# A change to a kernel

A Trainium2 kernel in Tile. Each change is traced through the code before it is run; then its result is given, and at the end why.

## The inputs

From the reference program:

~~~python
D_MODEL = 1024
BATCH = 1
SEQ = 1024
DEPTH = 1
D_FF = 2816
SSM_WIDTH = 512
SSM_GROUP = 16
SSM_GROUPS = SSM_WIDTH // SSM_GROUP
SSM_STATE = 64
DT_MIN = 1e-3
DT_MAX = 1e-1
ATT_HEADS = 8
ATT_HEAD_DIM = 64
ATT_WIDTH = ATT_HEADS * ATT_HEAD_DIM
GRID_W = 64
WIN_H = 8
WIN_W = 16
IN_COLS = SSM_WIDTH + 3 * ATT_WIDTH + 2 * D_MODEL
SPLITS = (SSM_WIDTH,
          SSM_WIDTH + ATT_WIDTH,
          SSM_WIDTH + 2 * ATT_WIDTH,
          SSM_WIDTH + 3 * ATT_WIDTH,
          SSM_WIDTH + 3 * ATT_WIDTH + D_MODEL)
EPS = 1e-6
NEG_INF = -1e30
kernel_name = "hybrid_s5_natten_macaron_encoder"
~~~

The reference program's inputs, by name, type and shape:

~~~text
x: float32 [1, 1024, 1024]
ffn1_norm: float32 [1, 1024]
ffn1_w_gate: float32 [1, 1024, 2816]
ffn1_w_up: float32 [1, 1024, 2816]
ffn1_w_down: float32 [1, 2816, 1024]
mix_norm: float32 [1, 1024]
w_in: float32 [1, 1024, 4096]
ssm_a_re_fwd: float32 [1, 32, 64]
ssm_a_im_fwd: float32 [1, 32, 64]
ssm_log_dt_fwd: float32 [1, 32]
ssm_b_re_fwd: float32 [1, 32, 64, 16]
ssm_b_im_fwd: float32 [1, 32, 64, 16]
ssm_c_re_fwd: float32 [1, 32, 16, 64]
ssm_c_im_fwd: float32 [1, 32, 16, 64]
ssm_a_re_bwd: float32 [1, 32, 64]
ssm_a_im_bwd: float32 [1, 32, 64]
ssm_log_dt_bwd: float32 [1, 32]
ssm_b_re_bwd: float32 [1, 32, 64, 16]
ssm_b_im_bwd: float32 [1, 32, 64, 16]
ssm_c_re_bwd: float32 [1, 32, 16, 64]
ssm_c_im_bwd: float32 [1, 32, 16, 64]
ssm_d: float32 [1, 512]
ssm_w_glu: float32 [1, 512, 512]
ssm_b_glu: float32 [1, 512]
att_rpb: float32 [1, 8, 15, 31]
w_branch_ssm: float32 [1, 512, 1024]
w_branch_att: float32 [1, 512, 1024]
w_out: float32 [1, 1024, 1024]
ffn2_norm: float32 [1, 1024]
ffn2_w_gate: float32 [1, 1024, 2816]
ffn2_w_up: float32 [1, 1024, 2816]
ffn2_w_down: float32 [1, 2816, 1024]
final_norm: float32 [1024]
~~~

## The kernel

This version passes the check below. Parts that the changes do not touch are left out, as marked.

~~~python
import itertools
import math
import concourse.bass as bass
import concourse.tile as tile
from concourse import mybir
F32 = mybir.dt.float32
F32R = mybir.dt.float32r
I32 = mybir.dt.int32
AF = mybir.ActivationFunctionType
ALU = mybir.AluOpType
PSUM = bass.MemoryType.PSUM
DRAM = bass.MemoryType.DRAM
P = 128
KD = 8
NT = 1024
HALF = 512
NF = 22
BLOCKS = [2, 2, 3, 3, 3, 3, 3, 3]
EPS = 1e-6
BIG = 1e30
G1, GM, G2, GF, DS, BG = 0, 8, 16, 24, 32, 36
NVEC = 40
WHOLE = slice(0, HALF)
NG = 32
NB = 16
RL = 240
PACE = 6
PHASE = 0
FILL = (36, 6, 6)
RATE = (0, 2, 4, 4, 4, 2)
FETCH = 17
GLU = 22
LATE = 29
GELU = (12, 8)
LEAD = (40,110)
def hs(half):
    return slice(half * HALF, half * HALF + HALF)
class Weights:
    def __init__(self, nc, pool):
        self.nc, self.pool = nc, pool
        self.units, self.loaded, self.split, self.at = [], 0, 0, 0
        self.raw, self.parts = {}, {}
    def plan(self, src):
        self.units.append(src)
    def load(self, upto):
        while self.loaded < min(upto, len(self.units)):
            src = self.units[self.loaded]
            n = src.shape[1]
            raw = self.pool.tile([P, 1024], F32, tag="wr", name="wr", bufs=3)
            if len(src.shape) == 3:
                n *= src.shape[2]
                self.nc.sync.dma_start(out=raw[:, :n].rearrange("p (d c) -> p d c", d=src.shape[1]), in_=src)
            else:
                self.nc.sync.dma_start(out=raw[:, :n], in_=src)
            self.raw[self.loaded] = (raw, n)
            self.loaded += 1
    def _split(self, upto):
        nc = self.nc
        while self.split < min(upto, len(self.units)):
            self.load(self.split + 1)
            raw, n = self.raw.pop(self.split)
            hi = self.pool.tile([P, 1024], F32R, tag="wh", name="wh", bufs=4)
            lo = self.pool.tile([P, 1024], F32R, tag="wl", name="wl", bufs=4)
            cuts = [0, P, n] if self.split < 2 else [0, n]
            for a, b in zip(cuts, cuts[1:]):
                nc.scalar.copy(hi[:, a:b], raw[:, a:b])
                nc.vector.tensor_tensor(
                    out=lo[:, a:b], in0=raw[:, a:b], in1=hi[:, a:b].bitcast(F32), op=ALU.subtract
                )
            self.parts[self.split] = (hi, lo)
            self.split += 1
            self.load(self.split + 3)
    def next(self, ahead=2):
        self._split(self.at + 1 + ahead)
        got = self.parts.pop(self.at)
        self.at += 1
        return got
class Body:
    def __init__(self, nc, tc, a, out, dbg=None):
        self.nc, self.tc, self.a, self.out, self.dbg = nc, tc, a, out, dbg or {}
    def mm(self, out, lhsT, rhs, start=True, stop=True):
        self.nc.tensor.matmul(out, lhsT, rhs, start=start, stop=stop)
    def bank(self, name="ps"):
        return self.psum.tile([P, HALF], F32, tag="ps", name=name, bufs=8)
    def pair(self, dt, name, pool=None, tag="b"):
        pool = pool or self.big
        return [pool.tile([P, HALF], dt, tag=tag, name=f"{name}{i}") for i in (0, 1)]
    def square_add(self, st, h, eng=None):
        nc, n = self.nc, h.shape[1]
        if "acc" not in st:
            st["acc"] = self.const.tile([P, HALF], F32, tag="acc", name="acc", bufs=2)
            nc.scalar.activation(out=st["acc"][:, :n], in_=h, func=AF.Square)
        else:
            sq = self.const.tile([P, HALF], F32, tag="sq", name="sq", bufs=2)
            nc.scalar.activation(out=sq[:, :n], in_=h, func=AF.Square)
            acc = st["acc"][:, :n]
            (eng or nc.gpsimd).tensor_tensor(out=acc, in0=acc, in1=sq[:, :n], op=ALU.add)
    def rsqrt(self, y, ps, t, m):
        nc = self.nc
        nc.scalar.activation(out=t, in_=ps, func=AF.Sqrt, bias=self.eps[:, 0:1])
        nc.vector.tensor_scalar(out=m, in0=ps, scalar1=EPS, scalar2=None, op0=ALU.add)
        nc.vector.reciprocal(y, t)
        nc.vector.tensor_tensor(out=t, in0=y, in1=y, op=ALU.mult)
        nc.vector.scalar_tensor_tensor(out=t, in0=t, scalar=-0.5, in1=m, op0=ALU.mult, op1=ALU.mult)
        nc.vector.scalar_tensor_tensor(out=y, in0=t, scalar=1.5, in1=y, op0=ALU.add, op1=ALU.mult)
    def rstd(self, st, half, then=None, n=HALF, keep=True):
        nc = self.nc
        ps, m = self.bank(), n // P
        for t in range(m):
            self.mm(ps[:, 2 * t : 2 * t + 2], st["acc"][:, t * P : t * P + P], self.ones[:, 0:2])
        new = lambda x: self.const.tile([P, 8], F32, tag=x, name=x, bufs=2)
        y = self.rt[half] = new("rt")
        self.rsqrt(y[:, : 2 * m], ps[:, : 2 * m], new("rtt")[:, : 2 * m], new("rtm")[:, : 2 * m])
        diag = self.const.tile([P, HALF], F32, tag="sq", name="diag", bufs=2)
        for t in range(m):
            nc.vector.tensor_scalar(
                out=diag[:, t * P : t * P + P], in0=self.ident, scalar1=y[:, 2 * t : 2 * t + 1], scalar2=float(NT),
                op0=ALU.mult, op1=ALU.mult,
            )
        def spread():
            ps = self.bank()
            self.mm(ps[:, :n], self.ones, diag[:, :n])
            if keep:
                self.rs[half] = self.const.tile([P, HALF], F32, tag="rs", name="rs", bufs=2)
                nc.scalar.copy(self.rs[half][:, :n], ps[:, :n])
            if then:
                then(self.rs[half] if keep else ps)
        self.defer(1, spread)
    def enter(self, h, k, half, gcol, u, pool, tag):
        nc = self.nc
        n = 16 if tag == "act" else None
        hi = pool.tile([P, HALF], F32R, tag=tag, name="uh", bufs=n)
        lo = pool.tile([P, HALF], F32R, tag=tag, name="ul", bufs=n)
        g = self.vecs[:, gcol + k : gcol + k + 1]
        nc.scalar.activation(out=hi, in_=h[k][half], func=AF.Copy, scale=g)
        nc.vector.scalar_tensor_tensor(
            out=lo, in0=h[k][half], scalar=g, in1=hi.bitcast(F32), op0=ALU.mult, op1=ALU.subtract
        )
        u[0][k][half], u[1][k][half] = hi, lo
    def new_u(self):
        return [[None, None] for _ in range(KD)], [[None, None] for _ in range(KD)]
    def defer(self, n, fn):
        self.later.append([n, fn])
    def poke(self):
        for item in list(self.later):
            item[0] -= 1
            if item[0] <= 0:
                self.later.remove(item)
                item[1]()
    def split(self, hi, lo, x):
        self.nc.scalar.copy(hi, x)
        self.nc.vector.tensor_tensor(out=lo, in0=x, in1=hi.bitcast(F32), op=ALU.subtract)
    def normed(self, h, gcol, u, place):
        sts = [{}, {}]
        def parts(d, half):
            self.enter(h, d, half, gcol, u, *place[half])
        def done(d, half):
            if half == 0 and d:
                parts(d - 1, 0)
            self.square_add(sts[half], h[d][half])
            if d == KD - 1:
                if half == 0:
                    parts(d, 0)
                else:
                    for k in range(KD):
                        parts(k, 1)
                self.defer(2, lambda: self.rstd(sts[half], half))
        done.sts = sts
        return done
    def passes(self, banks, w, cols, xh, xl, ks, halves=(0, 1), first=True, last=True):
        wh, wl = w
        n = len(ks)
        for part, xs in ((wh, (xh, xl)), (wl, (xh,))):
            for i, k in enumerate(ks):
                for j, x in enumerate(xs):
                    for half in halves:
                        st = first and part is wh and i == 0 and j == 0
                        sp = last and part is wl and i == n - 1
                        self.mm(banks[half], part[:, cols(i)], x[k][half], st, sp)
                        yield
    def run(self, gen):
        for _ in gen:
            pass
    def plan_ffn(self, W, wg, wu, wd):
        f0, pend = 0, []
        for n in BLOCKS:
            for i in range(n):
                W.plan(wg[f0 + i])
                W.plan(wu[f0 + i])
                if i == (f0 == BLOCKS[0]):
                    for src in pend:
                        W.plan(src)
            cols = slice(f0 * 256, (f0 + n) * 256)
            pend = [wd[d][:, cols] for d in range(4)] if n > 1 else [wd[:, :, cols].rearrange("d p c -> p d c")]
            f0 += n
        for src in pend:
            W.plan(src)
    def ffn(self, h, uh, ul, done, side, spans, fresh=False):
        nc, W = self.nc, self.W
        tile_f = {}
        col = lambda i: slice(i * P, i * P + P)
        def evac(f, gate, up, half):
            sg = self.tmp.tile([P, HALF], F32, tag="t1", name="sg", bufs=2)
            a = self.tmp.tile([P, HALF], F32, tag="t2", name="a", bufs=2)
            nc.vector.tensor_tensor(out=sg, in0=gate, in1=self.rs[half], op=ALU.mult)
            nc.scalar.activation(out=sg, in_=sg, func=AF.Silu)
            nc.vector.tensor_tensor(out=a, in0=up, in1=self.rs[half], op=ALU.mult)
            nc.vector.tensor_tensor(out=a, in0=a, in1=sg, op=ALU.mult)
            self.split(tile_f[f][0][half], tile_f[f][1][half], a)
        held, ended = [], []
        def settle():
            while held:
                evac(*held.pop(0))
        def gate_up(f):
            tile_f[f] = (self.pair(F32R, "ah"), self.pair(F32R, "al"))
            wg = W.next()
            wu = W.next() if f == 0 and fresh else None
            for halves in ((0,), (1,)) if f < 1 + fresh else ((0, 1),):
                g = {half: self.bank() for half in halves}
                u = None
                if wu and halves == (0,):
                    u = {0: self.bank()}
                    for k in range(KD):
                        for banks, w in ((g, wg), (u, wu)):
                            self.run(self.passes(banks, w, lambda i: col(k), uh, ul, [k], halves, k == 0, k == KD - 1))
                else:
                    self.run(self.passes(g, wg, col, uh, ul, range(KD), halves))
                self.poke()
                if f == 1 and halves == (1,):
                    settle()
                wu = wu or W.next()
                if not u:
                    u = {half: self.bank() for half in halves}
                    self.run(self.passes(u, wu, col, uh, ul, range(KD), halves))
                self.poke()
                held.extend((f, g[half], u[half], half) for half in halves)
            if f == 0 and not fresh:
                while self.later:
                    self.poke()
            if f or not fresh:
                settle()
            side()
        def last_down(f0, n):
            units = []
            for at, (half, sl) in enumerate(spans):
                xh, xl = ([{half: tile_f[f0 + i][j][half][:, sl]} for i in range(n)] for j in (0, 1))
                for dp in range(4):
                    if at == 0:
                        units.append(W.next(min(2, 3 - dp)))
                    while ended:
                        done(*ended.pop(0))
                    parts = (range(n - 1), range(n - 1, n)) if at == dp == 0 else (range(n),)
                    banks = [self.bank()[:, : sl.stop - sl.start] for _ in (0, 1)]
# ... lines 254 to 257 left out
                    for d in (0, 1):
# ... lines 259 to 261 left out
                        ended.append((2 * dp + d, half, sl))
                    if at == len(spans) - 1:
                        W._split(W.at + dp + 1)
                    self.poke()
                    side()
            while ended:
                done(*ended.pop(0))
        def down(f0, n):
            xh = [tile_f[f0 + i][0] for i in range(n)]
            xl = [tile_f[f0 + i][1] for i in range(n)]
            for dp in range(4):
                w = W.next() if n > 1 or dp == 0 else w
                o = 0 if n > 1 else dp * 256
                for d in (0, 1):
# ... lines 276 to 286 left out
        for n in BLOCKS:
            for i in range(n):
                gate_up(f0 + i)
                if i == (f0 == BLOCKS[0]) and prev:
                    down(*prev)
            prev = (f0, n)
            f0 += n
        last_down(*prev)
    def ssm_params(self, pool, keep):
        nc = self.nc
        raw = pool.tile([P, 3, NG], F32, name="sraw")
        nc.sync.dma_start(out=raw, in_=self.a["ssm_p"])
        are, aim, ldt = raw[:, 0, :], raw[:, 1, :], raw[:, 2, :]
        count = [0]
        def new():
            count[0] += 1
            return pool.tile([P, NG], F32, tag="sp", name=f"sp{count[0]}", bufs=14)
        def tt(x, y, op, out=None):
            out = new() if out is None else out
            nc.vector.tensor_tensor(out=out, in0=x, in1=y, op=op)
            return out
        def ts(x, s1, op0, s2=None, op1=None, out=None):
            out = new() if out is None else out
            if op1 is None:
                nc.vector.tensor_scalar(out=out, in0=x, scalar1=s1, scalar2=None, op0=op0)
            else:
                nc.vector.tensor_scalar(out=out, in0=x, scalar1=s1, scalar2=s2, op0=op0, op1=op1)
            return out
        def stt(x, s, y, op0, op1, out=None):
            out = new() if out is None else out
            nc.vector.scalar_tensor_tensor(out=out, in0=x, scalar=s, in1=y, op0=op0, op1=op1)
            return out
        MAGIC = 12582912.0
        def nearest(x, scale):
            n = ts(x, scale, ALU.mult, MAGIC, ALU.add)
            return ts(n, MAGIC, ALU.subtract, out=n)
        def exp(x):
# ... lines 324 to 335 left out
            e = pool.tile([P, NG], I32, tag="se", name="se", bufs=1)
# ... lines 337 to 378 left out
        L = pool.tile([P, 2, 9, NG], F32, name="lpow")
        def cmul(o, x, y, n):
            t = pool.tile([P, 4, NG], F32, tag="sc", name="sc", bufs=2)
            u = pool.tile([P, 4, NG], F32, tag="sc", name="sc", bufs=2)
            t, u = t[:, :n], u[:, :n]
            tt(x[0], y[0], ALU.mult, out=t)
            tt(x[1], y[1], ALU.mult, out=u)
            tt(t, u, ALU.subtract, out=o[0])
            tt(x[0], y[1], ALU.mult, out=t)
            tt(x[1], y[0], ALU.mult, out=u)
            tt(t, u, ALU.add, out=o[1])
        def lam(k, n=1):
            return (L[:, 0, k : k + n, :], L[:, 1, k : k + n, :])
        def wide(k, n):
            return tuple(x.to_broadcast([P, n, NG]) for x in lam(k))
# ... lines 394 to 406 left out
        self.f = keep.tile([P, 2, NG], F32, name="sf")
# ... lines 408 to 410 left out
        tt(ni, are, ALU.mult, out=u)
# ... lines 412 to 415 left out
        self.rho = keep.tile([P, NG], F32, name="rho")
# ... lines 417 to 419 left out
        self.rot = keep.tile([P, 7, 2, NG], F32, name="rot")
# ... lines 421 to 427 left out
        self.PW = keep.tile([P, 2, 8, NG], F32, name="pw")
        self.PO = keep.tile([P, 2, 8, NG], F32, name="po")
# ... lines 430 to 435 left out
    def ssm_k0(self, q):
        nc, pool = self.nc, self.ssm
        gs = slice(8 * q, 8 * q + 8)
        bc = pool.tile([P, 8, 64], F32, name="k0bc", bufs=1)
        nc.sync.dma_start(out=bc, in_=self.a["ssm_bc"][:, gs, :])
        yield
        bb = pool.tile([P, 4, P], F32, name="k0bb", bufs=1)
        t = pool.tile([P, P], F32, tag="lt", name="k0t", bufs=1)
# ... lines 444 to 450 left out
        ps = self.bank()[:, :P]
        self.mm(ps, bb[:, 0], bb[:, 2], True, False)
        self.mm(ps, bb[:, 1], bb[:, 3], False, True)
        o = pool.tile([P, P], F32, name="k0o", bufs=1)
# ... lines 455 to 461 left out
    def bbar(self, ore, oim, bc, gs, t, eng):
        n = bc.shape[1]
        fr = self.f[:, 0, gs].unsqueeze(2).to_broadcast([P, n, 16])
        fi = self.f[:, 1, gs].unsqueeze(2).to_broadcast([P, n, 16])
        br, bi = bc[:, :, 0:16], bc[:, :, 16:32]
        m = lambda o, x, y, op: eng.tensor_tensor(out=o, in0=x, in1=y, op=op)
        m(ore, br, fr, ALU.mult)
        m(t, bi, fi, ALU.mult)
        m(ore, ore, t, ALU.subtract)
        m(oim, bi, fr, ALU.mult)
        m(t, br, fi, ALU.mult)
        m(oim, oim, t, ALU.add)
    def load_bc(self, b):
        self.bc = self.ssm.tile([P, 2, 64], F32, tag="bc", name="bc", bufs=2)
        self.nc.sync.dma_start(out=self.bc, in_=self.a["ssm_bc"][:, 2 * b : 2 * b + 2, :])
    def ssm_prep(self, b):
        nc, pool, st = self.nc, self.ssm, {}
# ... lines 479 to 482 left out
        pad = pool.tile([P, 2, 2, 2, 16], F32, tag="pad", name="pad", bufs=1)
        bb = pool.tile([P, 2, 2, 16], F32, tag="bb", name="bb", bufs=1)
        t = pool.tile([P, 2, 16], F32, tag="bt", name="bt", bufs=1)
# ... lines 486 to 491 left out
        nci = pool.tile([P, 2, 16], F32, tag="nci", name="nci", bufs=1)
# ... lines 493 to 496 left out
        le = pool.tile([P, 2, 2, 8, 16], F32, tag="le", name="le", bufs=1)
        lo = pool.tile([P, 2, 2, 8, 16], F32, tag="lo", name="lo", bufs=4)
# ... lines 499 to 503 left out
        ):
            t = pool.tile([P, 2, 8, 16], F32, tag=tag, name=tag, bufs=1)
# ... lines 506 to 511 left out
        st.update(pad=pad, le=le, lo=lo)
        self.ss[b] = st
    def ssm_table(self, b):
        nc, pool, st = self.nc, self.ssm, self.ss[b]
        m = lambda o, x, y, op: nc.vector.tensor_tensor(out=o, in0=x, in1=y, op=op)
        if b % 2 == 0:
            tab = self.tab = pool.tile([P, 2, 4, P], F32, tag="tab", name="tab", bufs=1)
# ... lines 519 to 521 left out
            for i in range(7):
# ... lines 523 to 525 left out
                y = pool.tile([P, 2, 4, 64], F32, tag="tb", name="ty", bufs=1)[:, :, :, 0:n]
# ... lines 527 to 532 left out
    def ssm_operands(self, b):
        nc, pool, st = self.nc, self.ssm, self.ss[b]
        ps = self.bank()
# ... lines 536 to 539 left out
        let = pool.tile([P, 2, 2, P], F32, tag="let", name="let", bufs=2)
        nc.scalar.copy(let.rearrange("p a b c -> p (a b c)"), ps)
        st["let"] = let
        ps = self.bank()[0:32, 0 : 2 * P]
# ... lines 544 to 552 left out
        o = pool.tile([32, 2, P], F32, tag="ko", name="ko", bufs=1)
# ... lines 554 to 557 left out
    def ssm_loads(self, b):
        nc, pool, st = self.nc, self.ssm, self.ss[b]
        st["m"] = pool.tile([P, 2, P], F32, tag="mm", name="sm", bufs=3)
        st["u"] = pool.tile([P, 2, P], F32, tag="su", name="su", bufs=3)
        nc.sync.dma_start(out=st["u"], in_=self.zs[b])
        for g in (0, 1):
            src = bass.AP(
                tensor=self.rows.tensor, offset=self.rows.offset + (2 * b + g) * 16 * RL, ap=[[16, 8], [RL, 16], [1, P]]
            )
            nc.sync.dma_start(out=st["m"][:, g], in_=src)
    def ssm_enter(self, b):
        nc, pool, st = self.nc, self.ssm, self.ss[b]
        ps = self.bank().rearrange("p (c g j) -> p c g j", c=2, g=2)
        for c in (0, 1):
            for g in (0, 1):
                self.mm(ps[:, c, g], st["let"][:, c, g], st["u"][:, g])
        e = pool.tile([P, 2, 2, P], F32, tag="ev", name="ev", bufs=1)
        nc.scalar.copy(e[0:64], ps[0:64])
        nc.scalar.copy(e[64:128].rearrange("p c g j -> p (c g) j"), ps[64:128].rearrange("p c g j -> p (c g) j")[:, :, ::-1])
        st["e"] = e
    def rotate(self, x, st):
        nc, pool = self.nc, self.ssm
        tab, gs = st["tab"]
        c = tab[:, 0, gs, :].rearrange("p g j -> p (g j)")
        s = tab[:, 1, gs, :].rearrange("p g j -> p (g j)")
        ta = pool.tile([P, 2, 2 * P], F32, tag="ta", name="ta", bufs=1)
        tb = pool.tile([P, 2, 2 * P], F32, tag="tb", name="tb", bufs=1)
        xx = x.rearrange("p c g j -> p c (g j)")
        nc.vector.tensor_tensor(out=ta, in0=xx, in1=c.unsqueeze(1).to_broadcast([P, 2, 2 * P]), op=ALU.mult)
        nc.vector.tensor_tensor(out=tb, in0=xx, in1=s.unsqueeze(1).to_broadcast([P, 2, 2 * P]), op=ALU.mult)
        return ta, tb
    def ssm_scan(self, b):
        nc, pool, st = self.nc, self.ssm, self.ss[b]
        ta, tb = self.rotate(st["e"], st)
        yield
        w = pool.tile([P, 2, 2, P], F32, tag="ev", name="ww", bufs=1)
# ... lines 594 to 614 left out
    def ssm_leave(self, b):
        nc, pool, st = self.nc, self.ssm, self.ss.pop(b)
        ps = self.bank()[:, 0 : 2 * P]
        for g in (0, 1):
# ... lines 619 to 622 left out
        y = pool.tile([P, 2, P], F32, tag="sy", name="sy", bufs=1)
# ... lines 624 to 627 left out
    def ssm_steps(self):
        self.sx = self.ssm.tile([P, 2, 2, P], F32, name="sx", bufs=1)
# ... lines 630 to 633 left out
        for n in range(NB + 4):
# ... lines 635 to 648 left out
            if 0 <= n - 1 < NB:
                self.ssm_operands(n - 1)
            if n == 1 or (n % 4 == 0 and 0 < n < NB):
                next(k0[n // 4])
            yield
            if n < NB:
                self.ssm_prep(n)
            if n % 4 == 2 and n // 4 < 3:
                next(k0[n // 4 + 1])
            if n == 0 or (n % 4 == 3 and n // 4 < 3):
                next(k0[(n + 1) // 4])
            yield
# ... lines 661 to 676 left out
        for i in range(8):
            W.plan(a["w_br"][i])
        for i in range(16):
            W.plan(a["w_out"][i % 8])
    def ssm_inputs(self, u, pool, side):
        nc, W = self.nc, self.W
        col = lambda i: slice(i * P, i * P + P)
        view = lambda x: x.rearrange("p (c s r) -> p c s r", c=4, s=8)
        waiting = []
        def leave(c, banks):
            z = pool.tile([P, NT], F32, tag="z", name="z", bufs=2)
            zv = z.rearrange("p (s r c) -> p c s r", s=8, r=16)
            for half in (0, 1):
                src, rs = view(banks[half]), view(self.rs[half])
                nc.vector.tensor_tensor(
                    out=zv[:, 4 * half : 4 * half + 4], in0=src[:, :, ::-1], in1=rs[:, :, ::-1], op=ALU.mult
                )
            for b in range(4):
                for g in (0, 1):
                    o = 32 * b + 16 * g
                    nc.sync.dma_start(
                        out=self.zs[4 * c + b].rearrange("(s c) g j -> g c s j", s=8)[g],
                        in_=z[o : o + 16].rearrange("p (s j) -> p s j", s=8),
                    )
        for c in range(4):
            w = W.next()
            banks = {}
            for halves in ((0,), (1,)) if c == 0 else ((0, 1),):
                banks.update({half: self.bank() for half in halves})
                self.run(self.passes(banks, w, col, *u, range(KD), halves))
                self.poke()
            waiting.append((c, banks))
            if c:
                while self.later:
                    self.poke()
                while waiting:
                    leave(*waiting.pop(0))
            side()
    def gates(self, u):
        nc, W = self.nc, self.W
        for c in range(16):
            w = W.next()
            banks = [self.bank(), self.bank()]
            yield from self.passes(banks, w, lambda i: slice(i * P, i * P + P), *u, range(KD))
            for half in (0, 1):
                g = self.ssm.tile([P, HALF], F32, tag="g", name="g", bufs=2)
                nc.scalar.copy(g, banks[half])
                nc.sync.dma_start(out=self.gs[c, :, hs(half)], in_=g)
    def values(self, u, V):
        nc, W = self.nc, self.W
        for half in (0, 1):
            banks = [self.bank() for _ in range(4)]
            for q in range(4):
                wh, wl = W.next()
                for part, xs in ((wh, u), (wl, u[:1])):
                    for i in (0, 1):
                        k = 2 * q + i
                        for j, x in enumerate(xs):
                            for t in range(4):
                                self.mm(
                                    banks[t], x[k][half][:, t * P : t * P + P], part[:, i * HALF : i * HALF + HALF],
                                    k == 0 and j == 0 and part is wh, k == KD - 1 and part is wl,
                                )
                                yield
            for t in range(4):
                v = self.big.tile([P, HALF], F32, tag="b", name="V")
                nc.scalar.activation(out=v, in_=banks[t], func=AF.Copy, scale=self.rt[half][:, 2 * t : 2 * t + 1])
                V.append(v)
    def heads(self, u):
        nc, W = self.nc, self.W
        box = {}
        def queries_keys(hp, own, stage):
            got = []
            for which in (0, 1):
                w = W.next()
                banks = [self.bank(), self.bank()]
                if hp == 3 and which:
                    for k in range(KD):
                        yield from self.passes(
                            banks, w, lambda i: slice(k * P, k * P + P), *u, [k], (0, 1), k == 0, k == KD - 1
                        )
                else:
                    yield from self.passes(banks, w, lambda i: slice(i * P, i * P + P), *u, range(KD))
                place = (self.big, "b", None) if own else (self.mix, "qk", 8)
                hi, lo = ([place[0].tile([P, HALF], F32R, tag=place[1], name="qk", bufs=place[2]) for _ in (0, 1)] for _ in (0, 1))
                scale = 1.0 if which else -0.125
                for half in (0, 1):
                    t = stage.tile([P, HALF], F32, tag="st", name="qt", bufs=4)
                    nc.vector.tensor_tensor(out=t, in0=banks[half], in1=self.rs[half], op=ALU.mult)
                    nc.scalar.activation(out=hi[half], in_=t, func=AF.Copy, scale=scale)
                    nc.vector.scalar_tensor_tensor(
                        out=lo[half], in0=t, scalar=scale, in1=hi[half].bitcast(F32), op0=ALU.mult, op1=ALU.subtract
                    )
                got.append((hi, lo))
            box[hp] = got
        return queries_keys, box
    def attend(self, V, queries_keys, box, y, s, at):
        nc, pool = self.nc, self.mix
        bm = self.bm
        def fill(n):
            for _ in range(n):
                if next(filler, "end") == "end" and not jobs and not loaded:
                    next(ahead, None)
        def window(c):
            return max(c - 1, 0), min(c + 1, 7)
        def scores(hp, c):
            (qh, ql), (kh, kl) = box[hp]
            lo, hi = window(c)
            ps = [self.bank(), self.bank()]
            q = slice((c % 4) * P, (c % 4) * P + P)
            for half in (0, 1):
                a, b = max(lo, 4 * half), min(hi, 4 * half + 3)
                kk = slice((a - 4 * half) * P, (b - 4 * half + 1) * P)
                for i, (x, y) in enumerate(((qh, kh), (ql, kh), (qh, kl)) if a <= b else ()):
                    for e in (0, 1):
                        r = slice(64 * e, 64 * e + 64)
                        self.mm(ps[e][:, (a - lo) * P : (b - lo + 1) * P], x[c // 4][r, q], y[half][r, kk], i == 0, i == 2)
            return ps
        def soften(h, c, ps):
            lo, hi = window(c)
            n = (hi - lo + 1) * P
            t = bm[h][0 if 0 < c < 7 else 1]
            f0 = P if c == 0 else 0
            s = pool.tile([P, 384], F32, tag="s", name="s", bufs=6)
            sm = pool.tile([P, 4], F32, tag="sm", name="sm", bufs=6)
            nc.vector.tensor_tensor_reduce(
                out=s[:, :n], in0=ps[:, :n], in1=t[:, f0 : f0 + n], scale=1.0, scalar=3.0e38,
                op0=ALU.add, op1=ALU.min, accum_out=sm[:, 0:1],
            )
            nc.scalar.activation(
                out=s[:, :n], in_=s[:, :n], func=AF.Exp, bias=sm[:, 0:1], scale=-1.0, accum_out=sm[:, 1:2]
            )
            return s, sm
        def normalise(c, got):
            s, sm = got
            lo, hi = window(c)
            n = (hi - lo + 1) * P
            nc.vector.reciprocal(sm[:, 2:3], sm[:, 1:2])
            nc.vector.tensor_scalar(out=s[:, :n], in0=s[:, :n], scalar1=sm[:, 2:3], scalar2=None, op0=ALU.mult)
            return s
        def turn(c, s):
            lo, hi = window(c)
            n = hi - lo + 1
            ps = self.bank()
            for i in range(n):
                nc.tensor.transpose(ps[:, i * P : i * P + P], s[:, i * P : i * P + P], self.ident)
            pt = pool.tile([P, 384], F32, tag="pt", name="pt", bufs=4)
            nc.scalar.copy(pt[:, : n * P], ps[:, : n * P])
            return pt
        out = {}
        def values(hp, c, pt):
            lo, hi = window(c)
            half = c // 4
            if c % 4 == 0:
                out["ps"] = self.bank()
            ps = out["ps"]
            for i in range(lo, hi + 1):
                for e in (0, 1):
                    o = ps[64 * e : 64 * e + 64, (c % 4) * P : (c % 4) * P + P]
                    d = slice((2 * hp + e) * 64, (2 * hp + e) * 64 + 64)
                    self.mm(o, V[i][:, d], pt[e][:, (i - lo) * P : (i - lo + 1) * P], i == lo, i == hi)
            if c % 4 == 3 and hp < 3:
                t = pool.tile([P, HALF], F32, tag="yh", name="yh", bufs=2)
                nc.vector.tensor_copy(t, ps)
                nc.sync.dma_start(out=self.ya[hp, :, hs(half)], in_=t)
            elif c % 4 == 3:
                hi, lo = (self.big.tile([P, HALF], F32R, tag="b", name="at") for _ in (0, 1))
                self.split(hi, lo, ps)
                at[0][3][half], at[1][3][half] = hi, lo
        items = [(hp, c) for hp in range(4) for c in range(8)]
        jobs = [(y, self.sd, i, half, 0.5) for i in range(4) for half in (0, 1)]
        jobs += [(at, self.ya, i, half, 1.0) for i in range(3) for half in (0, 1)]
        stage, loaded = {}, []
        end = len(items)
        held, ending = [], iter(())
        filler = itertools.chain(
            *(queries_keys(hp, hp % 2 == 0, pool) for hp in (1, 2, 3)), self.glu(y, held)
        )
        ahead = self.merge_ahead(at)
        fill(FILL[0])
        for n in range(end + 3):
            if n % 8 == 3 and n // 8 < 3:
                self.bias(2 * (n // 8) + 2)
                self.bias(2 * (n // 8) + 3)
            if n < end:
                hp, c = items[n]
                ps = scores(hp, c)
                stage[n] = [soften(2 * hp + e, c, ps[e]) for e in (0, 1)]
            if n == end - 1:
                ending = self.glu_end(y, held, s)
            if 0 <= n - 1 < end:
                stage[n - 1] = [normalise(items[n - 1][1], x) for x in stage[n - 1]]
            for _ in range(2 * (n >= end)):
                next(ending, None)
            fill(FILL[1] + (n >= GLU) + 2 * (n >= LATE))
            if 0 <= n - 2 < end:
                stage[n - 2] = [turn(items[n - 2][1], x) for x in stage[n - 2]]
            fill(FILL[2] + (n >= GLU) + 2 * (n >= LATE))
            if 0 <= n - 3 < end:
                values(*items[n - 3], stage.pop(n - 3))
            for _ in range(RATE[min(max(n - FETCH, 0), len(RATE) - 1)]):
                if loaded:
                    self.fetched(loaded.pop(0))
                if jobs and len(loaded) < 2 and (len(jobs) > 6 or n > GLU + 4 and len(jobs) > 2 or n >= LATE):
                    loaded.append(self.fetch(jobs.pop(0), pool))
        self.run(ahead)
        self.run(ending)
    def bias(self, h):
        nc, pool = self.nc, self.pre
        raw = pool.tile([P, 384], F32, tag="raw", name="raw", bufs=1)
        src = self.a["rpb"][h]
        nc.sync.dma_start(out=raw, in_=bass.AP(tensor=src.tensor, offset=src.offset, ap=[[1, P], [1, 384]]))
        self.bm[h] = []
        for i in (0, 1):
            if h // 2 % 2:
                t = self.const.tile([P, HALF], F32, tag=("acc", "sq")[h % 2], name="bm", bufs=2)[:, :384]
            else:
                t = pool.tile([P, 384], F32, tag="bm", name="bm", bufs=4)
            nc.gpsimd.tensor_tensor(out=t, in0=self.mask[:, i, :], in1=raw[:, ::-1], op=ALU.subtract)
            self.bm[h].append(t)
    def ssm_outputs(self, i):
        nc = self.nc
        y = self.tmp.tile([P, NT], F32, tag="y", name="y", bufs=2)
        nc.sync.dma_start(out=y, in_=self.ys[i * P : i * P + P])
        return y
    def gelu(self):
        nc = self.nc
        view = lambda x: x.rearrange("p (t r c) -> p c t r", t=4, r=16)
        ys, fs, qs = {}, {}, {}
        ys[0] = self.ssm_outputs(0)
        yield
        for n in range(9):
            i, j = n // 2, n % 2
            if n < 8:
                if j == 0:
                    if i < 3:
                        ys[i + 1] = self.ssm_outputs(i + 1)
                    fs[i] = [self.tmp.tile([P, HALF], F32, tag="yf", name="yf", bufs=4) for _ in (0, 1)]
                yj = ys[i][:, hs(j)]
                q = qs[n] = self.tmp.tile([P, HALF], F32, tag="gq", name="gq", bufs=2)
                nc.scalar.activation(out=q, in_=yj, func=AF.Square)
                nc.vector.tensor_scalar(out=q, in0=q, scalar1=0.044715, scalar2=1.0, op0=ALU.mult, op1=ALU.add)
                nc.vector.tensor_tensor(out=q, in0=q, in1=yj, op=ALU.mult)
            if n:
                i, j = (n - 1) // 2, (n - 1) % 2
                q, yj = qs.pop(n - 1), ys[i][:, hs(j)]
                nc.scalar.activation(out=q, in_=q, func=AF.Tanh, scale=math.sqrt(2.0 / math.pi))
                for half in (0, 1):
                    fv = fs[i][half].rearrange("p (c t r) -> p c t r", c=4, t=8)
                    c = slice(4 * half, 4 * half + 4)
                    nc.vector.scalar_tensor_tensor(
                        out=fv[:, :, 4 * j : 4 * j + 4], in0=view(q)[:, c], scalar=1.0, in1=view(yj)[:, c],
                        op0=ALU.add, op1=ALU.mult,
                    )
                if j:
                    for half in (0, 1):
                        nc.sync.dma_start(out=self.sd[i, :, hs(half)], in_=fs[i][half])
            yield
    def glu(self, y, held):
        nc, W = self.nc, self.W
        for d in range(4):
            w = W.next()
            banks = [self.bank(), self.bank()]
            yield from self.passes(banks, w, lambda i: slice(i * P, i * P + P), *y, range(4))
            for half in (0, 1):
                g = self.big.tile([P, HALF], F32, tag="b", name="gy")
                nc.scalar.activation(
                    out=g, in_=banks[half], func=AF.Identity, bias=self.vecs[:, BG + d : BG + d + 1]
                )
                held.append((d, half, g))
        for d, half, _ in held:
            t = self.big.tile([P, HALF], F32, tag="b", name="gt")
            hi, lo = (y[i][d][half].bitcast(F32) for i in (0, 1))
            nc.gpsimd.tensor_tensor(out=t, in0=hi, in1=lo, op=ALU.add)
            y[0][d][half] = t
    def glu_end(self, y, held, s):
        nc = self.nc
        def sigmoid(i):
            if i < len(held):
                nc.scalar.activation(out=held[i][2], in_=held[i][2], func=AF.Sigmoid)
        def times(i):
            if i < len(held):
                d, half, g = held[i]
                nc.vector.tensor_tensor(out=g, in0=g, in1=y[0][d][half], op=ALU.mult)
        sigmoid(0)
        sigmoid(1)
        times(0)
        for i, (d, half, g) in enumerate(held):
            sigmoid(i + 2)
            times(i + 1)
            hi, lo = (self.big.tile([P, HALF], F32R, tag="b", name="sp") for _ in (0, 1))
            self.split(hi, lo, g)
            s[0][d][half], s[1][d][half] = hi, lo
            yield
    def fetch(self, job, pool):
        t = pool.tile([P, HALF], F32, tag="st", name="ft", bufs=4)
        self.nc.sync.dma_start(out=t, in_=job[1][job[2], :, hs(job[3])])
        return job, t
    def fetched(self, got):
        (out, _, i, half, scale), t = got
        nc = self.nc
        hi, lo = (self.big.tile([P, HALF], F32R, tag="b", name="fp") for _ in (0, 1))
        nc.scalar.activation(out=hi, in_=t, func=AF.Copy, scale=scale)
        nc.vector.scalar_tensor_tensor(
            out=lo, in0=t, scalar=scale, in1=hi.bitcast(F32), op0=ALU.mult, op1=ALU.subtract
        )
        out[0][i][half], out[1][i][half] = hi, lo
    def merge_ahead(self, a):
        W = self.W
        ahead, ba = self.ahead = [W.next(), W.next(1)], {}
        for d in (0, 1):
            banks = [self.bank(), self.bank()]
            yield from self.passes(banks, ahead[d], lambda i: slice((4 + i) * P, (5 + i) * P), *a, range(3), (0, 1), True, False)
            for half in (0, 1):
                ba[d, half] = banks[half]
    def merge(self, s, a):
        nc, W = self.nc, self.W
        mh, ml, g, bs, ended = [], [], {}, {}, []
        def load():
            if loads:
                d, half = loads.pop(0)
                ready.append((d, half))
                for i in (0, 1):
                    t = self.tmp.tile([P, HALF], F32, tag="gl", name="gl", bufs=6) if d else self.big.tile(
                        [P, HALF], F32, tag="b", name="gl"
                    )
                    g[d, i, half] = t
                    nc.sync.dma_start(out=t, in_=self.gs[8 * i + d, :, hs(half)])
        def scaled(u):
            for i in (0, 1):
                t = g[u[0], i, u[1]]
                nc.vector.tensor_tensor(out=t, in0=t, in1=self.rs[u[1]], op=ALU.mult)
        def sigmoid(u):
            for i in (0, 1):
                t = g[u[0], i, u[1]]
                nc.scalar.activation(out=t, in_=t, func=AF.Sigmoid)
        def product(x, w, o, half, ks=range(4), ps=None):
            banks = {half: ps or self.bank()}
            col = lambda i: slice((o + ks[i]) * P, (o + ks[i]) * P + P)
            self.run(self.passes(banks, w, col, *x, ks, (half,), 0 in ks, 3 in ks))
            return banks[half]
        loads = [(d, half) for d in range(KD) for half in (0, 1)]
        ready = []
        for _ in range(5):
            load()
        for _ in range(4):
            scaled(ready[0])
            sigmoid(ready.pop(0))
        ahead, ba = self.ahead
        for d in (0, 1):
            for half in (0, 1):
                bs[d, half] = product(s, ahead[d], 0, half)
        W._split(W.at + 2)
        for d in range(KD):
            w = ahead.pop(0) if ahead else W.next()
            pool, tag, n = (self.big, "b", None) if d < 4 else (self.tmp, "act", 16)
            hi, lo = ([pool.tile([P, HALF], F32R, tag=tag, name="m", bufs=n) for _ in (0, 1)] for _ in (0, 1))
            for half in (0, 1):
                x, y = g.pop((d, 0, half)), g.pop((d, 1, half))
                ps = bs.pop((d, half)) if d < 2 else product(s, w, 0, half)
                nc.vector.tensor_tensor(out=x, in0=x, in1=ps, op=ALU.mult)
                ps = product(a, w, 4, half, (3,), ba.pop((d, half))) if d < 2 else product(a, w, 4, half)
                nc.vector.tensor_tensor(out=y, in0=y, in1=ps, op=ALU.mult)
                nc.gpsimd.tensor_tensor(out=x, in0=x, in1=y, op=ALU.add)
                while ended:
                    self.split(*ended.pop(0))
                ended.append((hi[half], lo[half], x))
                if d and ready:
                    scaled(ready[0])
                    sigmoid(ready.pop(0))
                if d and (d, half) > (1, 0):
                    load()
            mh.append(hi)
            ml.append(lo)
        self.split(*ended.pop(0))
        return mh, ml
    def project(self, m, h, done):
        nc, W = self.nc, self.W
        for half in (0, 1):
            for d in range(KD):
                w = W.next()
                ps = {half: self.bank()}
                self.run(self.passes(ps, w, lambda i: slice(i * P, i * P + P), *m, range(KD), (half,)))
                self.poke()
                nc.vector.tensor_tensor(out=h[d][half], in0=h[d][half], in1=ps[half], op=ALU.add)
                done(d, half)
    def build(self):
        nc, tc, a = self.nc, self.tc, self.a
        pool = lambda name, bufs=1, **kw: tc.tile_pool(name=name, bufs=bufs, **kw)
        with pool("const") as const, pool("w", 3) as wp, pool("big", 48) as big, pool("dram", space=DRAM) as dram, pool(
            "psum", 8, space=PSUM
        ) as psum, tc.manual_schedule():
            self.const, self.big, self.psum = const, big, psum
            self.later, self.rs, self.rt = [], {}, {}
            self.W = W = Weights(nc, wp)
            scratch = lambda name, shape: dram.tile(shape, F32, name=name)
            self.zs = scratch("zs", [NB, P, 2, P])
            self.ys = scratch("ys", [4 * P, NT])
            self.rows = scratch("rows", [NG, 16, RL])
            self.k0s = scratch("k0s", [4, P, P])
            self.gs = scratch("gs", [16, P, NT])
            self.ya = scratch("ya", [4, P, NT])
            self.sd = scratch("sd", [4, P, NT])
            self.hd = scratch("hd", [KD, P, NT])
# ... lines 1081 to 1084 left out
            self.vecs = const.tile([P, NVEC], F32, name="vecs")
# ... lines 1086 to 1092 left out
            self.ident = const.tile([P, P], F32, name="ident")
            nc.sync.dma_start(out=self.ident, in_=a["ident"])
            self.ones = const.tile([P, P], F32, name="ones")
            nc.vector.memset(self.ones, 1.0 / NT)
            self.eps = const.tile([P, 1], F32, name="eps")
# ... lines 1098 to 1100 left out
            with pool("ffn1", 2) as self.tmp:
                u = self.new_u()
                place = ((self.tmp, "act"), (big, "b"))
                for half in (0, 1):
                    for k in range(KD):
                        self.enter(h, k, half, G1, u, *place[half])
                        if half == 0 and k < 2:
                            W._split(k + 1)
                W._split(3)
# ... lines 1110 to 1115 left out
                def done1(d, half, sl):
                    mix_done(d, half)
                    nc.sync.dma_start(out=self.hd[d][:, hs(half)], in_=h[d][half])
                self.ffn(h, *u, done1, nothing, [(0, WHOLE), (1, WHOLE)], True)
            with pool("keep") as keep:
# ... lines 1121 to 1124 left out
                with pool("ssm") as self.ssm:
                    self.ss = {}
                    g = self.ssm_steps()
                    V = []
                    rest = itertools.chain(self.gates(um), self.values(um, V))
                    for n, _ in enumerate(rest):
                        if n % PACE == PHASE and not LEAD[0] < n < LEAD[1] and next(g, "end") == "end":
                            break
                    self.run(g)
            yp, s, at = (([[None, None] for _ in range(4)], [[None, None] for _ in range(4)]) for _ in (0, 1, 2))
            with pool("pre") as self.pre:
                self.bm = {}
                self.mask = self.pre.tile([P, 2, 384], F32, name="mask")
                nc.sync.dma_start(out=self.mask, in_=a["mask"])
                with pool("glu") as self.tmp:
# ... lines 1140 to 1145 left out
                    for n, _ in enumerate(rest):
                        if n > GELU[0] and n % GELU[1] == 0:
                            next(g, None)
                    self.run(g)
                with pool("mix") as self.mix:
                    self.attend(V, queries_keys, box, yp, s, at)
            with pool("ffn2", 2) as self.tmp:
# ... lines 1153 to 1160 left out
                sts = [{} for _ in spans]
                last = len(spans) - 1
                def finish(at, rs):
                    half, sl = spans[at]
                    n = sl.stop - sl.start
                    for k in range(KD):
# ... lines 1167 to 1174 left out
                        o = half * HALF
                        eng = nc.scalar if at == last and k % 2 else nc.sync
                        eng.dma_start(out=self.out[k][:, o + sl.start : o + sl.stop], in_=t)
                def done2(d, half, sl):
                    t, at = h[d][half][:, sl], spans.index((half, sl))
                    self.square_add(sts[at], t, nc.vector if at else nc.gpsimd)
                    if at < last:
                        nc.scalar.activation(out=t, in_=t, func=AF.Copy, scale=self.vecs[:, GF + d : GF + d + 1])
                    if d == KD - 1:
                        then = lambda rs: finish(at, rs)
                        self.defer(2, lambda: self.rstd(sts[at], half, then, sl.stop - sl.start, at < last))
                self.ffn(h, *u, done2, nothing, spans)
                while self.later:
                    self.poke()
def layout(inputs):
# ... lines 1190 to 1192 left out
    def tiles(w, n=P):
        k, m = w.shape
        return c(w.reshape(k // P, P, m // n, n).transpose(2, 1, 0, 3).reshape(m // n, P, k // P * n))
# ... lines 1196 to 1234 left out
def program(nc, arrays):
    a = {
        n: nc.dram_tensor(f"in_{n}", v.shape, mybir.dt.from_np(v.dtype), kind="ExternalInput").ap()
        for n, v in arrays.items()
    }
    out = nc.dram_tensor("out", (KD, P, NT), F32, kind="ExternalOutput").ap()
    with tile.TileContext(nc) as tc:
        Body(nc, tc, a, out).build()
def kernel(**inputs):
    import numpy as np
    import concourse.bacc as bacc
    from concourse.bass_utils import run_bass_kernel_spmd
    arrays = layout(inputs)
    nc = bacc.Bacc("TRN2", target_bir_lowering=False, num_devices=1)
    program(nc, arrays)
    r = run_bass_kernel_spmd(nc, [{f"in_{n}": v for n, v in arrays.items()}], core_ids=[0])
    y = np.asarray(r.results[0]["out"]).reshape(1024, 64, 16).transpose(2, 1, 0).reshape(1, 1024, 1024)
    return np.ascontiguousarray(y)
~~~

## The check

Each version is built for the chip and then run in the instruction-level simulator with its race detector on. The run must end, and the outputs must be finite and agree with the reference within bounds. A version can fail by a data race, a semaphore race, a deadlock, NaN or inf, wrong values, a read of memory that it has not written, or a refusal by the build. The simulator fills memory that was never written with NaN and refuses most reads of bytes that still belong to an earlier tile. Tile gives a tile its slot at its first write; tiles of one tag take their slots in the order in which the code first writes them, while other ready work may be reordered; a deadlock over slots is found when the kernel is built. The race detector takes semaphore waits and drains, with what follows from them, as order. Queue order serves between TensorE's matmuls and transposes, except in the row-tile case below; on another engine it does not order a compute instruction's write after an earlier compute instruction's read, whatever the distance. It also counts as data races, when nothing orders them, two engines on one PSUM bank and 32-partition quadrant, reads included; two matmuls from different row tiles of one tiling mode into one bank and quadrant; and two Pool instructions in which different Q7 cores both read or both write the same 16 partitions, the cores being counted from each operand's start partition. A wait on an engine's compute instruction covers its earlier compute instructions. Most reads of SBUF or PSUM bytes last written under another tensor's name are refused, padding included.

## Change 1, to the kernel above

~~~diff
--- before.py
+++ after.py
@@ -27,7 +27,7 @@
 PACE = 6
 PHASE = 0
 FILL = (36, 6, 6)
-RATE = (0, 2, 4, 4, 4, 2)
+RATE = (2, 3, 3, 2)
 FETCH = 17
 GLU = 22
 LATE = 29
@@ -874,10 +874,11 @@
             fill(FILL[2] + (n >= GLU) + 2 * (n >= LATE))
             if 0 <= n - 3 < end:
                 values(*items[n - 3], stage.pop(n - 3))
+            if n > FETCH:
+                while loaded:
+                    self.fetched(loaded.pop(0))
             for _ in range(RATE[min(max(n - FETCH, 0), len(RATE) - 1)]):
-                if loaded:
-                    self.fetched(loaded.pop(0))
-                if jobs and len(loaded) < 2 and (len(jobs) > 6 or n > GLU + 4 and len(jobs) > 2 or n >= LATE):
+                if jobs and (len(jobs) > 6 or n > GLU + 4 and len(jobs) > 2 or n >= LATE):
                     loaded.append(self.fetch(jobs.pop(0), pool))
         self.run(ahead)
         self.run(ending)
~~~

### Trace

1. The diff, hunk by hunk.
 - Hunk 1: `RATE` goes from `(0, 2, 4, 4, 4, 2)` to `(2, 3, 3, 2)`. It sets the trips per step `n` of the fetch loop in `attend`, so it sets how many `ft` tiles (tag "st", bufs=4, pool mix) are written by `nc.sync.dma_start`.
 - Hunk 2: `fetched` moves out of that loop under `if n > FETCH: while loaded:`. It reads "st" and writes `fp` tiles (tag "b", pool big). The guard `len(loaded) < 2` is gone.

2. Trips per step. The index is `min(max(n - FETCH, 0), len(RATE) - 1)` with FETCH = 17. For every n from 0 to 17 the index is 0. The earlier table gave 0 trips there; the new one gives 2. n=18 and n=19 give 3, and from n=20 on it is 2.

3. Run by hand. `jobs` starts with 8 + 6 = 14, and `len(jobs) > 6` admits the first eight. n=0 fetches ft1, ft2; n=1 ft3, ft4; n=2 ft5, ft6; n=3 ft7, ft8. Then 6 jobs are left, and `n > GLU + 4` holds further ones back until n=27. `fetched` is closed for all n up to 17, so the readers of ft1 to ft8 are first written at n=18. In the earlier form each trip drained before it fetched.

4. Does the data exist that early? `self.sd` is written by `gelu`, whose generator is finished by `self.run(g)` before `attend`. The early DRAM reads have their producer, so this suspicion closes.

5. Do eight waiting tiles fit tag "st"? `fetch` takes `tag="st", name="ft", bufs=4`. Four slots exist. `qt` in `queries_keys` shares them, because `stage` is the same pool (`pool = self.mix`). One `passes` over 8 k gives 3 x 8 x 2 = 48 yields. `fill(FILL[0])` takes 36 and each n takes 12, so 48 are taken by the end of n=0. The first `qt` pair is traced at n=1, before ft3. Its readers, the Copy and the subtract, follow at once, so both slots come free. ft3 and ft4 then make four live `ft` tiles. ft5 at n=2 needs a slot from ft1 to ft4, and each of those is released only by `fetched` at n=18.

6. Could the scheduler pull the n=18 readers forward and so free a slot? `fetched` writes `hi` into tag "b" of big, and first writes within a tag keep code order. The question is what stands before it in "b". `queries_keys(hp, hp % 2 == 0, pool)` gives hp=2 `own` true, so `place = (self.big, "b", None)`. hp=1 uses yields 1 to 96; hp=2's first product ends at yield 144. The 145th call comes at n=9: 36 + 9 x 12 = 144 were taken before it. So hp=2's "b" tiles `hi`, `lo` are first written in code at n=9, ahead of the `fp` tiles of n=18.

7. Those "b" tiles are written from `t`, a `qt` tile in tag "st" that is first written after ft5 to ft8 in code order. The chain is:
 - ft5 waits for ft1 to ft4 to be released;
 - their release waits for the `fp` writes;
 - the `fp` writes come after hp=2's `hi` in tag "b";
 - hp=2's `hi` reads a `qt` that stands behind ft5 in tag "st".
 The chain closes on itself, so reordering ready work does not open it.

8. Without reordering it closes sooner. hp=1's second product is evacuated at n=5 (the 97th call), where `nc.vector.tensor_tensor(out=t, ...)` needs an "st" slot behind ft8. The Trainium skill's PSUM page states that the VectorE queue is strict FIFO, so the subtract of `fetched`, later on that queue, cannot pass it. The weight and bias loads on the sync queue also stand behind ft5.

9. Remaining places. Does `y` exist when `glu` is traced? The filler reaches `glu` after 288 yields: 36 + 21 x 12 = 288 before n=21, while all eight y jobs are handed to `fetched` at n=18. There is no None operand.
 The late jobs: at n=27 and n=28 two each (ya for hp 0 and 1, long written). From n=29 come the last two, for hp=2, whose `values` ran at n=26 at the latest. They are drained one step later, so `merge_ahead` sees `loaded` empty. At most 2 are loaded at once there, which is within 4 slots.
 Operand types and shapes in `fetched` are unchanged.

10. Weighing. The only fault found is the slot cycle of steps 5 to 7: eight `ft` tiles held over four "st" slots from n=2 to n=18, with `qt` users in between. It is certain on every schedule, and it is met when slots are assigned during the build, before any value or race could count. The forecast is a deadlock.

Verdict before the run: it deadlocks (chance of passing: 3 in 100).

### Result

The version deadlocked.

~~~text
DeadlockException: Deadlock detected!
Tile ft_9173 (needed by I-9174, InstDMACopy from kernel.py::974) is waiting for a slot of tag 'st' of pool 'mix' (bufs=4); all of that tag's slots are held by ft_9071, ft_9073, ft_9127, ft_9129.
Tile ps_9375 (needed by I-9377, InstMatmult from kernel.py::82) is waiting for a slot of tag 'ps' (without tag= or offset=, a tile's tag is its name) of pool 'psum' (bufs=8); all of that tag's slots are held by ps_9113, ps_9114, ps_9239, ps_9342, ps_9343, ps_9350, ps_9356, ps_9374.
If the tiles on a line above must be live at the same time, raise bufs= for their tag or give some of them another tag.
  line 1250, in kernel: program(nc, arrays)
  line 1242, in program: with tile.TileContext(nc) as tc:
~~~

## Trying a fix

Steps 2, 3 and 5 found it: `ft_9173` is ft5, and `ft_9071`, `ft_9073`, `ft_9127`, `ft_9129` are ft1 to ft4 on the four "st" slots. `ps_9375`, with the "ps" holders, is likely the stall downstream. Fetching has to start at `FETCH`, one step before draining.

~~~diff
--- before.py
+++ after.py
@@ -878,5 +878,5 @@
                 while loaded:
                     self.fetched(loaded.pop(0))
-            for _ in range(RATE[min(max(n - FETCH, 0), len(RATE) - 1)]):
+            for _ in range(RATE[min(n - FETCH, len(RATE) - 1)] if n >= FETCH else 0):
                 if jobs and (len(jobs) > 6 or n > GLU + 4 and len(jobs) > 2 or n >= LATE):
                     loaded.append(self.fetch(jobs.pop(0), pool))
~~~

Steps 17, 18 and 19 now fetch 2, 3 and 3, each batch drained a step later, so at most three `ft` tiles are live. The `qt` pairs come at n=17, before the first fetch, and at n=21, after the last y drain. `glu` starts at n=21 with `y` complete. The late jobs peak at two. The remaining risk is tag "b": n=18 writes two pairs instead of one, but likely freed inputs make room. Chance of passing: 88 in 100.

The patched version passed the check.

The pass confirms that holding the fetches back until `n >= FETCH` cures the slot deadlock; the patched version was not run on a chip. It gives up only the fetches before n=17 and keeps the batch drain. "Fetching has to start at `FETCH`" is too strong: the kernel before the change starts it at n=18 and still completes `y` at n=20. A 0 put in front of `(2, 3, 3, 2)` would not do, since the last three y drains would then come at n=21, after that step's fills have reached `y[0][2][1]` in `glu`. The room in tag "b" rested on left-out lines; the build found enough.

## Why change 1 failed

The rule that decides the case comes from the check's description: tiles of one tag are first written in code order, so neither a later reader's tile nor a `qt` can be moved past the tiles that hold it up. Before the change, the leading 0 of `RATE`, with each trip draining before it fetched, protected these lines.

The trace in hindsight. The forecast was right. Steps 2, 3 and 5 decided it, and steps 6 and 7 close the cycle against reordering. Recounting agrees: 48 yields per product, `qt` at n=1 and n=5, hp=2's at n=9, `glu` after 288 yields, late jobs at n=27, 28 and 29.

Step 8 leans on the engine's run-time FIFO, which is not what a build-time slot wait obeys; steps 6 and 7 carry the proof without it. The trace did not foresee the PSUM line. Step 9's slot count for the late jobs could not be tested in the failing version; the patched version, which keeps the late jobs at the same steps, passed.

To carry over. When a change moves the drain of a fetch loop behind a condition, run the rate index from the first trip and compare the tiles fetched before each drain with the tag's bufs, counting other users of that tag. Where they exceed it, ask whether the drain's own output tiles stand, in code order, behind a first write that waits for the same slots.
